# A change to a kernel

A Trainium2 kernel in raw Bass. Each change is traced through the code before it is run; then its result is given, and at the end why.

## The inputs

From the reference program:

~~~python
D_MODEL = 2048
BATCH = 1
SEQ = 256
DEPTH = 1
CHUNK = 64
D_MIX = D_MODEL
N_GROUPS = 4
GROUP_W = D_MIX // N_GROUPS
HEAD_DIM = 64
A_HEADS = GROUP_W // HEAD_DIM
A_HEAD_DIM = HEAD_DIM
A_LORA_W = 64
A_LORA_A = 64
A_LORA_G = 128
A_GN_EPS = A_HEAD_DIM * 1e-5
B_HEADS = GROUP_W // HEAD_DIM
B_HEAD_DIM = HEAD_DIM
IDX_HEADS = 4
IDX_DIM = 64
TOPK_MAX = 256
Q_BLOCK = 128
C_HEADS = GROUP_W // HEAD_DIM
C_HEAD_DIM = HEAD_DIM
LEFT_CHUNKS = 8
REL_CLIP = 256
D_HEADS = GROUP_W // HEAD_DIM
D_KEY_DIM = HEAD_DIM // 2
D_VAL_DIM = HEAD_DIM
RET_GN_EPS = 1e-5
D_FF = 256 * ((8 * D_MODEL // 3 + 255) // 256)
CONV_W = 3
LN_EPS = 1e-5
DEEPNORM_ALPHA = (2 * DEPTH) ** 0.25
DEEPNORM_BETA = (8 * DEPTH) ** -0.25
A_SPLITS = (GROUP_W, GROUP_W, GROUP_W, A_LORA_W, A_LORA_A, A_LORA_G)
B_SPLITS = (GROUP_W, B_HEAD_DIM, B_HEAD_DIM, IDX_HEADS * IDX_DIM, IDX_DIM, IDX_HEADS)
C_SPLITS = (GROUP_W, GROUP_W, GROUP_W)
A_COLS = sum(A_SPLITS)
B_COLS = sum(B_SPLITS)
def setup_inputs(seed: int = 0) -> dict:
    key = jax.random.key(seed)
    ks = iter(jax.random.split(key, 32))
    nrm = lambda shape, scale: jax.random.normal(next(ks), shape, F32) * scale
    L = DEPTH
    return {
        'x': nrm((BATCH, SEQ, D_MODEL), 1.0),
        'c': nrm((BATCH, D_MODEL), 1.0),
        'w_mod': nrm((L, D_MODEL, 6 * D_MODEL), 0.2 * D_MODEL ** -0.5),
        'b_mod': nrm((L, 6 * D_MODEL), 0.01),
        'w_in': nrm((L, D_MODEL, N_IN), D_MODEL ** -0.5),
        'rwkv_mu': jax.random.uniform(next(ks), (L, A_COLS), F32),
        'rwkv_w0': jax.random.uniform(next(ks), (L, GROUP_W), F32, -6.0, 1.0),
        'rwkv_w2': nrm((L, A_LORA_W, GROUP_W), 0.1 * A_LORA_W ** -0.5),
        'rwkv_a0': nrm((L, GROUP_W), 0.1),
        'rwkv_a2': nrm((L, A_LORA_A, GROUP_W), 0.1 * A_LORA_A ** -0.5),
        'rwkv_g2': nrm((L, A_LORA_G, GROUP_W), A_LORA_G ** -0.5),
        'rwkv_kk': 0.85 + nrm((L, GROUP_W), 0.05),
        'rwkv_ka': 1.0 + nrm((L, GROUP_W), 0.05),
        'rwkv_rk': nrm((L, A_HEADS, A_HEAD_DIM), 0.1),
        'rwkv_ln_g': 1.0 + nrm((L, GROUP_W), 0.02),
        'rwkv_ln_b': nrm((L, GROUP_W), 0.02),
        'chunk_rel_bias': nrm((L, C_HEADS, 2 * REL_CLIP + 1), 0.1),
        'w_out': nrm((L, D_MIX, D_MODEL), DEEPNORM_BETA * D_MIX ** -0.5),
        'ln1_g': 1.0 + nrm((L, D_MODEL), 0.02),
        'ln1_b': nrm((L, D_MODEL), 0.02),
        'w_up': nrm((L, D_MODEL, 2 * D_FF), D_MODEL ** -0.5),
        'conv_w': nrm((L, CONV_W, D_FF), CONV_W ** -0.5),
        'conv_b': nrm((L, D_FF), 0.02),
        'w_down': nrm((L, D_FF, D_MODEL), DEEPNORM_BETA * D_FF ** -0.5),
        'ln2_g': 1.0 + nrm((L, D_MODEL), 0.02),
        'ln2_b': nrm((L, D_MODEL), 0.02),
    }
def setup_inputs(seed=0):
    import zlib
    import numpy as np
    out = dict(_drawn_inputs(seed))
    spreads = {}
    factors = {'b_mod': 3.5,
     'rwkv_w2': 8.0,
     'rwkv_a0': 8.0,
     'rwkv_a2': 8.0,
     'rwkv_kk': 8.0,
     'rwkv_ka': 7.767,
     'rwkv_ln_g': 25.128,
     'rwkv_ln_b': 26.469,
     'chunk_rel_bias': 41.836,
     'ln1_g': 2.714,
     'ln1_b': 2.771,
     'conv_b': 8.0,
     'ln2_g': 22.997,
     'ln2_b': 22.07}
    for name, (base, spread) in spreads.items():
        noise = np.random.default_rng([zlib.crc32(name.encode()), seed]).standard_normal(out[name].shape)
        drawn = base * np.exp(spread * noise) if base else spread * noise
        out[name] = jnp.asarray(drawn.astype(out[name].dtype))
    for name, factor in factors.items():
        out[name] = (out[name] * factor).astype(out[name].dtype)
    return out
~~~

## The kernel

This version passes the check below. Parts that the changes do not touch are left out, as marked.

~~~python
import concourse.bass as bass
from concourse import mybir
from contextlib import ExitStack
D, T, P = 2048, 256, 128
KT = D // P
CHUNK, HD = 64, 64
GW = 512
HEADS = GW // HD
D_FF = 256 * ((8 * D // 3 + 255) // 256)
FT = D_FF // P
A_COLS, B_COLS, C_COLS, D_COLS = 3 * GW + 256, GW + 2 * HD + 4 * 64 + 64 + 4, 3 * GW, 2 * 256 + 2 * GW
B0, C0, D0 = A_COLS, A_COLS + B_COLS, A_COLS + B_COLS + C_COLS
# ... lines 13 to 18 left out
RING = 4
AHEAD = 3
FIRST_RING = 8
N_IN_BLOCKS, N_OUT_BLOCKS, N_UP, N_DOWN_BLOCKS = 12, 4, D_FF // 512, 4
CH_IN = KT // 2
CH_DOWN = FT // 2
N0_OUT = N_IN_BLOCKS * CH_IN
N0_UP = N0_OUT + N_OUT_BLOCKS * CH_IN
N0_DOWN = N0_UP + 2 * N_UP * CH_IN
N_ALL = N0_DOWN + N_DOWN_BLOCKS * CH_DOWN
MOD_W = 1024
MOD_PARTS = 6 * D // MOD_W
# ... lines 31 to 33 left out
SH1, SC1, GT1, SH2, SC2, GT2 = (16 * i for i in range(6))
# ... lines 35 to 37 left out
LEVELS = 6
# ... lines 39 to 41 left out
PR = dict(mu=0, w0=14, a0=18, kk=22, ka=26, rk=30, conv_b=34, conv2=34 + FT,
          conv0=128, conv1=128 + FT, ln1_g=128 + 2 * FT, ln1_b=128 + 2 * FT + 16)
# ... lines 44 to 53 left out
K_BLOCK, R_BLOCK, V_BLOCK, QI_BLOCK, LORA = 0, 1, 2, 3, "lora"
# ... lines 55 to 59 left out
        return (b, 4 * g, 4) if b == LORA else (b, 4 * g + 2 * (i in (1, 4, 6)), 2)
    if n < 4 * CH_IN:
        return QI_BLOCK, 4 * (n - GROUPS * GROUP_CHUNKS), 4
    b, j = divmod(n, CH_IN)
    return b, 2 * j, 2
DONE_IN = {23: K_BLOCK, 24: LORA, 26: R_BLOCK, 28: V_BLOCK, 32: QI_BLOCK} | \
# ... lines 66 to 72 stand in the diff
RW_TO = RW_FROM + UNITS * len(RW) // 2
AT_FROM = RW_TO + 2
MIX = [("indexer", i) for i in range(4)] + [("attention", i) for i in range(2 * (HEADS + 2))] + \
      [("retention", i) for i in range(5)] + [("norm", i) for i in range(2)]
FINISH = ["sa0", "state", "rhs1", "y1"]
def rw_stage(n, half):
    k = 2 * (n - RW_FROM) + half
    return (k // len(RW), RW[k % len(RW)]) if 0 <= k < UNITS * len(RW) else (None, "")
def finish_step(n, half):
    u, stage = rw_stage(n, half)
    if u and stage in FINISH:
        return u - 1, FINISH.index(stage)
# ... lines 85 to 108 left out
def step(names, name, u):
    return u * len(names) + names.index(name) + 1
def encoder_layer(nc, x, c, w_mod, b_mod, w_in, rwkv_mu, rwkv_w0, rwkv_w2, rwkv_a0, rwkv_a2, rwkv_g2,
                  rwkv_kk, rwkv_ka, rwkv_rk, rwkv_ln_g, rwkv_ln_b, chunk_rel_bias, w_out, ln1_g, ln1_b,
# ... lines 113 to 117 left out
    def sb(name, shape, off_kb, dt=f32):
        return nc.alloc_sbuf_tensor_at(name, shape, dt, offset=base + int(off_kb * 1024))
# ... lines 120 to 122 left out
    HH = sb("HH", [P, 2, KT, T], 48, f32r)
    HHI, HLO = HH[:, 0, :, :], HH[:, 1, :, :]
    LN2G, LN2B = sb("LN2G", [P, D], 48), sb("LN2B", [P, D], 56)
    GB2, ZT2 = sb("GB2", [P, D], 64), sb("ZT2", [P, 512], 76)
# ... lines 127 to 149 left out
    RH, SA = sb("RH", [P, P], 183), sb("SA", [P, P], 183.5)
    AR, BH, KH = sb("AR", [P, 2, 2, P], 184), sb("BH", [P, T], 186), sb("KH", [P, T], 187)
    RN, SQ = sb("RN", [P, 4, T], 188), sb("SQ", [P, 4, T], 154.25)
    PB, PTB = sb("PB", [P, 2, 384], 147), sb("PTB", [P, 2, 384], 150)
    SC, RL, SEL = sb("SC", [P, 384], 153), sb("RL", [P, 2, T], 154.5), sb("SEL", [P, 384], 156.5, bf16)
    STD, BIA = sb("STD", [P, 2, 384], 157.25), sb("BIA", [P, HEADS, T], 160.25)
# ... lines 156 to 162 stand in the diff
    LN1B = [sb("LN1B0", [P, D // 2], 193), sb("LN1B1", [P, D // 2], 201)]
    ACC2 = [sb("ACC2A", [P, MOD_W], 120), sb("ACC2B", [P, MOD_W], 164)]
    MODR2 = sb("MODR2", [P, RING, MOD_W], 144)
    CFT = sb("CFT", [P, CF_W], 192)
    PCOL, BMC, MC = sb("PCOL", [P, 256], 198), sb("BMC", [P, 96], 199), sb("MC", [P, 96], 199.5)
    SM = sb("SM", [P, 224], 199.875)
# ... lines 169 to 175 left out
    def pc(name, i=0):
        return PCOL[:, PR[name] + i:PR[name] + i + 1]
    def bc(ap, shape):
        return ap.unsqueeze(len(shape) - 1).broadcast_to(shape)
    IDENT, ONES, HEADS2, FLIP = cf("ident"), cf("ones"), cf("heads2"), cf("flip")
# ... lines 181 to 184 left out
    NM, SUM, REC = SM[:, 56:72], SM[:, 72:104], SM[:, 104:120]
# ... lines 186 to 188 left out
    BST, MV = SM[:, 56:104], SM[:, 104:112]
    SCG, SHB, CONV = SM[:, 120:136], SM[:, 136:152], SM[:, 152:168]
    with ExitStack() as ctx:
        def sem(name):
            return ctx.enter_context(nc.semaphore(name))
        GG = ctx.enter_context(nc.psum_tensor("G", [P, 4, 512], f32))
        MM = ctx.enter_context(nc.psum_tensor("M", [P, 4, 512], f32))
        G, M = [GG[:, i, :] for i in range(4)], [MM[:, i, :] for i in range(4)]
        raw_in = [sem(f"raw_in{i}") for i in range(RING)]
        mod_in = [sem(f"mod_in{i}") for i in range(FIRST_RING)]
        hi_done, lo_done = sem("hi_done"), sem("lo_done")
        w_used = sem("w_used")
        evac = [sem("evac_even"), sem("evac_odd")]
        mod_done, mod_sum, mod_col = sem("mod_done"), sem("mod_sum"), sem("mod_col")
        brow_in = sem("brow_in")
        c_in, cf_in, x_in, prow_in = sem("c_in"), sem("cf_in"), sem("x_in"), sem("prow_in")
# ... lines 205 to 211 stand in the diff
        lora_pe, prep_dve, prep_act = sem("lora_pe"), sem("prep_dve"), sem("prep_act")
        lnab_in, vw_act, vw_pe = sem("lnab_in"), sem("vw_act"), sem("vw_pe")
        centred, squared, var_sum, std_done = sem("centred"), sem("squared"), sem("var_sum"), sem("std_done")
        a_gate, a_done = sem("a_gate"), sem("a_done")
        ix_pe, ix_act, ix_dve, sel_done = sem("ix_pe"), sem("ix_act"), sem("ix_dve"), sem("sel_done")
        at_s, at_max, at_exp, at_turn, at_pt, at_pv, at_y = (sem("at_" + n) for n in
                                                            ("s", "max", "exp", "turn", "pt", "pv", "y"))
        ret_s, ret_m, ret_pv, ret_y, d_done = (sem("ret_" + n) for n in ("s", "m", "pv", "y", "done"))
        y_pe, y_hi, y_lo = sem("y_pe"), sem("y_hi"), sem("y_lo")
        gb_dve, gb_pe, gb_act = sem("gb_dve"), sem("gb_pe"), sem("gb_act")
        ln_var, ln_std, zn_done, zn_pe = sem("ln_var"), sem("ln_std"), sem("zn_done"), sem("zn_pe")
        x1_done = sem("x1_done")
        conv_cp, g_pre, g_sig = sem("conv_cp"), sem("g_pre"), sem("g_sig")
        g_low, g_sum, g_conv, g_mul = sem("g_low"), sem("g_sum"), sem("g_conv"), sem("g_mul")
        u_low, u_sum, f_prod, acc2_in = sem("u_low"), sem("u_sum"), sem("f_prod"), sem("acc2_in")
        f_hi, f_lo = sem("f_hi"), sem("f_lo")
        out_ready, out_sent, row0_done = [sem("out_ready0"), sem("out_ready1")], sem("out_sent"), sem("row0_done")
        dve_own, zeroed, evac_lora, rw_flip = sem("dve_own"), sem("zeroed"), sem("evac_lora"), sem("rw_flip")
# ... lines 230 to 233 left out
        EV1 = [EV0[0] + 4, EV0[1] + 4]
# ... lines 235 to 237 left out
        RAW_SHIFT = raw_count(N0_OUT) - 16 * (N0_OUT // RING + 1)
# ... lines 239 to 244 left out
        def pair(b):
            if b == V_BLOCK:
                return M[0], M[1]
            return (M[2],) if b == LORA else (G[2 * (b % 2)], G[2 * (b % 2) + 1])
        def out_pair(b):
# ... lines 250 to 255 stand in the diff
            d, r = dst[:, s, :, :], RAW[:, s, :, :]
            two = lambda lo: r[:, :, lo:lo + 64].unsqueeze(2).broadcast_to((P, 2, 2, 64))
            return [(d[:, :, 0:128].rearrange("p k (a n) -> p k a n", a=2), two(0)),
                    (d[:, :, 128:256].rearrange("p k (a n) -> p k a n", a=2), two(128)),
                    (d[:, :, 256:320], r[:, :, 64:128]), (d[:, :, 320:324], r[:, :, 192:196])]
        block = ctx.enter_context(nc.Block())
        @block.sync
        def _(sp):
# ... lines 264 to 270 left out
            for g, name, src, n in [
# ... lines 272 to 275 left out
                    (1, "conv1", cw(1), FT), (1, "ln1_g", r128(ln1_g), KT), (1, "ln1_b", r128(ln1_b), KT)]:
                r = PR[name] - 128 * g
                sp.dma_start(PROW[r:r + n, g, :], src).then_inc(prow_in, 16)
# ... lines 279 to 281 left out
            cols = {K_BLOCK: [(GW, GW)], LORA: [(3 * GW, 256)], R_BLOCK: [(0, GW)], V_BLOCK: [(2 * GW, GW)],
# ... lines 283 to 289 left out
            for n in range(N0_OUT):
# ... lines 291 to 299 left out
                if n == FIRST_CHUNKS + 5:
                    sp.wait_ge(h_lo, KT)
# ... lines 302 to 312 left out
            with sp.Fori(0, N_OUT_BLOCKS) as b:
                for j in range(CH_IN):
                    sp.wait_ge(lo_done, b * CH_IN + (N0_OUT + j - RING + 1))
                    sp.dma_start(RAW[:, j % RING, :, :], wo[:, 2 * j:2 * j + 2, ds(b * 512, 512)])\
                      .then_inc(raw_in[j % RING], 16)
            with sp.Fori(0, N_UP) as i:
                for j in range(2 * CH_IN):
                    half, jj = divmod(j, CH_IN)
                    sp.wait_ge(lo_done, i * (2 * CH_IN) + (N0_UP + j - RING + 1))
# ... lines 322 to 335 left out
            for n in range(4):
                t, cols = n // 2, slice(n % 2 * (D // 2), (n % 2 + 1) * (D // 2))
                sp.wait_ge(out_ready[t], n % 2 + 1)
                sp.dma_start(ov[:, t, cols], X1[:, t, cols]).then_inc(out_sent, 16)
            sp.wait_ge(out_sent, 64)
        @block.gpsimd
        def _(pool):
# ... lines 343 to 376 left out
            pool.wait_ge(zn_pe, 8)
            pool.wait_ge(zn_done, 4)
            pool.wait_ge(h_lo, 2 * KT)
# ... lines 380 to 389 left out
            pool.dma_start(LN1G[:, :], ln1_g[0, :].partition_broadcast(P)).then_inc(lnp_in, 16)
# ... lines 391 to 394 left out
        def _(act):
            def split_hi(n):
                if n < WHOLE or n >= N_ALL:
                    return
                s = n % RING
                act.wait_ge(raw_in[s], raw_count(n))
                if n >= RING:
                    act.wait_ge(w_used, n - RING + 1)
                if n // CH_IN == 5:
                    for dst, src in dup_views(WHI, s):
                        ins = act.activation(dst, src, ACT.Copy)
                    ins.then_inc(hi_done, 1)
                else:
                    act.activation(WHI[:, s, :, :], RAW[:, s, :, :], ACT.Copy).then_inc(hi_done, 1)
            def split_hi_at(s, groups, n):
                act.wait_ge(raw_in[s], groups * 16 + (RAW_SHIFT + 16))
                act.wait_ge(w_used, n + (1 - RING))
                act.activation(WHI[:, s, :, :], RAW[:, s, :, :], ACT.Copy).then_inc(hi_done, 1)
            act.wait_ge(c_in, 16)
            act.activation(CSG, CCOL, ACT.Sigmoid).then_inc(silu_c, 1)
            act.activation(SM[:, 220:221], CCOL[:, 0:1], ACT.Copy).then_inc(hi_done, WHOLE)
            for g, (dst, n) in enumerate([(PCOL[:, 0:122], 122), (PCOL[:, 128:248], 120), (BMC[:, :], 96)]):
                act.wait_ge(pcol_pe, g + 1)
                act.activation(dst, M[g][:, 0:n], ACT.Copy).then_inc(pcol_done, 1)
            for r in range(8):
                act.wait_ge(xt_pe, r + 1)
                act.activation(XT[:, 2 * r:2 * r + 2, :], G[r % 4][:, :], ACT.Copy).then_inc(xt_act, 1)
            for n in range(AHEAD):
                split_hi(n)
            for kt in range(KT):
# ... lines 425 to 427 left out
                act.wait_ge(h_new, kt + 1)
                act.activation(HHI[:, kt, :], XT[:, kt, :], ACT.Copy).then_inc(h_hi, 1)
            def evac_in(b):
                act.wait_ge(w_used, DONE_AT[b])
                banks = pair(b)
                if b in A_TILES:
                    for i in range(2 * len(banks)):
                        j = A_TILES[b] + i
                        act.activation(PA[:, j, :], banks[i // 2][:, (i % 2) * T:(i % 2) * T + T],
                                       ACT.Copy, scale=OMU[:, j:j + 1]).then_inc(mixed, 1)
                    return
                e = evac[b % 2]
                if b == QI_BLOCK:
                    act.activation(BQI[:, :, :], banks[0][:, :], ACT.Copy).then_inc(e, 1)
                elif b in (4, 6):
                    for i in range(2):
                        act.activation((BQ if b == 4 else CQ)[:, 2 * i:2 * i + 2, :], banks[i][:, :], ACT.Copy,
                                       scale=HD ** -0.5).then_inc(e, 1)
                elif b == 5:
                    act.activation(BK[:, :, :], banks[0][:, :], ACT.Copy).then_inc(e, 1)
                    act.activation(VWT[0:68, :], banks[1][0:68, 0:T], ACT.Copy).then_inc(vw_act, 1)
                elif b == 7:
                    for i in range(2):
                        act.activation(CK[:, 2 * i:2 * i + 2, :], banks[i][:, :], ACT.Copy).then_inc(e, 1)
                elif b in (8, 10):
                    for i in range(2):
                        act.activation((CV if b == 8 else DV)[:, i, :], banks[i][:, :], ACT.Copy).then_inc(e, 1)
# ... lines 455 to 457 left out
            def setup(what):
# ... lines 459 to 468 left out
                elif what == "squares":
                    act.wait_ge(evac[0], EV[K_BLOCK])
                    for u in range(UNITS):
                        act.activation(SQ[:, u, :], PA[:, 4 + u, :], ACT.Square, scale=pc("kk", u)).then_inc(kn_sq, 1)
# ... lines 473 to 486 left out
            def rwkv(u, stage):
                def pe():
                    act.wait_ge(rw_pe, step(RW, stage, u))
                if stage == "turn":
# ... lines 491 to 493 left out
                    act.activation(BON.rearrange("p (c h) -> p c h", c=2)[:, :, 2 * u:2 * u + 2],
                                   M[3][:, 256:260], ACT.Copy).then_inc(rw_act, 1)
# ... lines 496 to 499 left out
                elif stage == "rhs0":
                    pe()
                    act.activation(RH[:, :], M[2][:, 0:128], ACT.Copy).then_inc(rw_act, 1)
                elif stage == "sa0":
                    pe()
                    act.activation(SA[:, :], M[3][:, 0:128], ACT.Copy).then_inc(rw_act, 1)
                elif stage == "state":
                    pe()
                    act.activation(YA[:, 0, u * P:(u + 1) * P], M[0][:, 0:128], ACT.Copy).then_inc(rw_act, 1)
                elif stage == "rhs1":
                    pe()
                    act.activation(RH[:, 0:64], M[2][:, 0:64], ACT.Copy)
                    act.activation(RH[:, 64:128], M[3][:, 0:64], ACT.Copy).then_inc(rw_act, 1)
                    if u + 1 < UNITS:
                        decays(u + 1)
                elif stage == "sa1":
                    pe()
                    act.activation(SA[:, :], M[0][:, 0:128], ACT.Copy).then_inc(rw_act, 1)
                elif stage == "y1":
                    pe()
                    act.activation(YA[:, 1, u * P:u * P + 64], M[2][:, 0:64], ACT.Copy)
                    act.activation(YA[:, 1, u * P + 64:(u + 1) * P], M[3][:, 0:64], ACT.Copy).then_inc(rw_act, 1)
# ... lines 522 to 534 left out
            def attention(g, h):
                if h < HEADS:
# ... lines 537 to 540 left out
                    for t, (a, b) in enumerate([(0, 128), (128, 384)]):
                        k = g * 16 + t * 8 + h
                        ins = act.activation(PB[:, i % 2, a:b], M[i % 2][:, a:b], ACT.Exp,
                                             bias=NM[:, 2 * h + t:2 * h + t + 1], accum_out=SUM[:, k:k + 1])
                    ins.then_inc(at_exp, 1)
                if 1 <= h <= HEADS:
# ... lines 547 to 550 left out
                    act.activation(PTB[:, i % 2, :], M[2][:, 0:384], ACT.Copy).then_inc(at_pt, 1)
            def retention(a):
                if a == 4:
                    act.wait_ge(ret_pv, HEADS)
                    for t in range(2):
                        act.activation(YD[:, t, :], M[2 + t][:, :], ACT.Copy).then_inc(ret_y, 1)
# ... lines 557 to 560 left out
            for n in range(FIRST_CHUNKS, N0_OUT):
                for half in range(2):
                    u, f = due
                    if f in (0, 1):
                        head_norm(f, YA[:, :, u * P:(u + 1) * P], YSU[:, :, :], slice(4 * u, 4 * u + 4), u + 1)
                    if half == 1:
                        split_hi(n + AHEAD)
# ... lines 568 to 583 left out
                if n == DONE_AT[5]:
                    act.wait_ge(vw_pe, 1)
                    act.activation(BVW[:, :, :], G[3][:, 256:512].rearrange("p (t n) -> p t n", t=2)[:, :, 0:68],
                                   ACT.Copy).then_inc(evac[1], 1)
                if n == 10 * CH_IN - 1:
                    act.wait_ge(a_done, 1)
                if n + 1 < N0_OUT and n + 1 in DONE_IN:
                    evac_in(DONE_IN[n + 1])
            def y_tiles(rs):
                for r in rs:
                    act.wait_ge(y_pe, r + 1)
                    act.activation(HHI[:, 2 * r:2 * r + 2, :], M[r % 4][:, :], ACT.Copy).then_inc(y_hi, 1)
# ... lines 596 to 598 left out
            y_tiles((4, 5))
            for n in range(N0_OUT, N0_OUT + 4):
                split_hi(n + AHEAD)
            y_tiles((6, 7))
            for n in range(N0_OUT + 4, N0_OUT + 6):
                split_hi(n + AHEAD)
# ... lines 605 to 619 stand in the diff
                act.wait_ge(f_prod, i + 1)
                act.activation(FHI[:, ds(i * 4, 4), :], GF[:, :, :], ACT.Copy).then_inc(f_hi, 1)
            def up_block(i, early=0):
                for j in range(2 * CH_IN):
                    if j >= early:
                        split_hi_at((j + AHEAD) % RING, i * (2 * CH_IN // RING) + (N0_UP + j + AHEAD) // RING,
                                    i * (2 * CH_IN) + (N0_UP + j + AHEAD))
                    if j == 1 and not early:
                        f_high(i - 1)
                    if j == CH_IN - 1:
                        act.wait_ge(w_used, i * (2 * CH_IN) + (N0_UP + CH_IN))
                        if not early:
                            act.wait_ge(u_sum, i)
                        act.activation(SF[:, :, :], GG[:, :, T:2 * T], ACT.Copy).then_inc(g_low, 1)
                    if j == CH_IN:
# ... lines 635 to 638 left out
                        for k in range(4):
                            act.activation(GF[:, k, :], SUMS[:, k, :], ACT.Identity,
                                           scale=CONV[:, 4 + k:5 + k], bias=CONV[:, k:k + 1]).then_inc(g_pre, 1)
# ... lines 642 to 644 left out
                    if j == 2 * CH_IN - 1:
                        act.wait_ge(g_mul, i + 1)
                        act.wait_ge(w_used, i * (2 * CH_IN) + (N0_UP + 2 * CH_IN))
                        act.activation(SF[:, :, :], MM[:, :, T:2 * T], ACT.Copy).then_inc(u_low, 1)
            up_block(0, len(EARLY))
            with act.Fori(1, N_UP) as i:
                up_block(i)
            for n in range(N0_DOWN, N_ALL):
                split_hi(n + AHEAD)
# ... lines 654 to 656 left out
                if n == N0_DOWN + 2:
                    act.wait_ge(w_used, N0_DOWN)
                    for nb in range(4):
                        act.activation(GB2[:, nb * 512:(nb + 1) * 512], G[nb][:, :], ACT.Identity, bias=ONES[:, 0:1]).then_inc(gb_act, 1)
            for t in range(2):
                act.wait_ge(ln_var, 3 + t)
                act.activation(MV[:, 4 * t + 2:4 * t + 3], MV[:, 4 * t + 1:4 * t + 2], ACT.Sqrt,
                               bias=EPS[:, 0:1]).then_inc(ln_std, 1)
        @block.vector
        def _(dve):
            own = [0, None]
            def mark(ins):
                own[0] += 1
                return ins.then_inc(dve_own, 1)
            def settle():
                dve.wait_ge(dve_own, own[0] if own[1] is None else own[1] + own[0])
            def split_lo(n):
                if n < WHOLE or n >= N_ALL:
                    return
                s = n % RING
                dve.wait_ge(hi_done, n + 1)
                if n // CH_IN == 5:
                    for (dst, src), (h, _) in zip(dup_views(WLO, s), dup_views(WHI, s)):
                        ins = dve.tensor_tensor(dst, src, h.bitcast(f32), ALU.subtract)
                    ins.then_inc(lo_done, 1)
                else:
                    dve.tensor_tensor(WLO[:, s, :, :], RAW[:, s, :, :], WHI[:, s, :, :].bitcast(f32),
                                          ALU.subtract).then_inc(lo_done, 1)
            def split_lo_at(s, n):
                dve.wait_ge(hi_done, n + 1)
                dve.tensor_tensor(WLO[:, s, :, :], RAW[:, s, :, :], WHI[:, s, :, :].bitcast(f32),
                                  ALU.subtract).then_inc(lo_done, 1)
            def mod_add(m, t):
# ... lines 690 to 697 left out
                else:
                    dve.wait_ge(mod_done, q)
                    ins = dve.scalar_tensor_tensor(a, w, ck, a, ALU.mult, ALU.add)
                ins.then_inc(mod_done, 1)
            def mod_cols(m):
                dve.wait_ge(mod_sum, m + 1)
                if m < GROUPS:
                    two = lambda a: a[:, 0:32].rearrange("p (s k) -> p s k", s=2)[:, :, 4 * m:4 * m + 4]
                    dve.tensor_tensor(two(MC), M[3][:, 0:8].rearrange("p (s k) -> p s k", s=2), two(BMC), ALU.add)\
                       .then_inc(mod_col, 1)
                    return
                at = slice(8 * m + 16, 8 * m + 24)
                dve.tensor_tensor(MC[:, at], M[3][:, 0:8], BMC[:, at], ALU.add)\
                   .then_inc(mod_col, 1)
# ... lines 712 to 715 left out
            settle()
            for t in range(KT):
                mod_add(0, t)
            dve.wait_ge(pcol_done, 3)
            mark(dve.tensor_scalar(OMU, PCOL[:, 0:14], -1.0, 1.0, ALU.mult, ALU.add))
            mark(dve.tensor_scalar(BMC[:, SC1:SH2], BMC[:, SC1:SH2], 1.0, None, ALU.add))
            mark(dve.tensor_scalar(BMC[:, SC2:96], BMC[:, SC2:96], 1.0, None, ALU.add))
# ... lines 723 to 729 stand in the diff
                dve.tensor_scalar(XT[:, kt, :], XT[:, kt, :], MC[:, SC1 + kt:SC1 + kt + 1],
                                  MC[:, SH1 + kt:SH1 + kt + 1], ALU.mult, ALU.add).then_inc(h_new, 1)
            for g in range(GROUPS):
                mod_add(g + 1, 0)
                mod_cols(g)
                dve.wait_ge(mod_col, g + 1)
# ... lines 736 to 738 left out
                for kt in range(4 * g, 4 * g + 4):
                    h_split(kt, 0)
                if g == 0:
                    for n in range(AHEAD):
                        split_lo(n)
                if g < GROUPS - 1:
                    for t in range(MODS_BESIDE_H, KT):
                        mod_add(g + 1, t)
                        if t % 2:
                            split_lo(g * GROUP_CHUNKS + t // 2 - 1 + AHEAD)
            def evac_in(b):
                e, banks = evac_lora if b == LORA else evac[b % 2], pair(b)
                if b in A_TILES:
                    for i in range(2 * len(banks)):
                        j = A_TILES[b] + i
                        dve.wait_ge(mixed, MIXED[b] + 2 * (i // 2) + 2)
                        dve.scalar_tensor_tensor(PA[:, j, 1:T], banks[i // 2][:, (i % 2) * T:(i % 2) * T + T - 1],
                                                 pc("mu", j), PA[:, j, 1:T], ALU.mult, ALU.add).then_inc(e, 1)
# ... lines 757 to 765 left out
            def setup(what):
# ... lines 767 to 771 left out
                elif what.startswith("inverse"):
                    settle()
# ... lines 774 to 803 left out
            def rwkv(u, stage):
                def done(ins):
# ... lines 806 to 841 left out
                elif stage.startswith("dx"):
                    pe()
                    last = stage == f"dx{LEVELS}"
# ... lines 845 to 871 left out
            def head_norm(part, y, squares, s, count, eps):
# ... lines 873 to 876 left out
                if part == 0:
# ... lines 878 to 881 left out
                    dve.tensor_tensor(yv, yv, spread(s1), ALU.add).then_inc(centred, 1)
                elif part == 1:
# ... lines 884 to 886 left out
                    dve.tensor_scalar(s2, s2, 1.0 / HD, eps, ALU.mult, ALU.add).then_inc(var_sum, 1)
# ... lines 888 to 920 left out
            def indexer(i):
                if i == 0:
                    dve.wait_ge(evac[1], EV[5])
# ... lines 924 to 932 left out
                dve.scalar_tensor_tensor(sc, RL[:, i % 2, 0:w], W4[:, i:i + 1],
                                         sc if h else CBT[:, CB["band"] + a:CB["band"] + a + w],
                                         ALU.mult, ALU.add).then_inc(ix_dve, 1)
# ... lines 936 to 983 left out
            for n in range(FIRST_CHUNKS, N0_OUT):
                for half in range(2):
# ... lines 986 to 1009 left out
                    if half == 1 and ld:
                        split_lo(n + AHEAD)
# ... lines 1012 to 1019 left out
                if n == N0_OUT - 2:
                    dve.wait_ge(brow_in, 16)
                    dve.wait_ge(mod_done, MODS_IN)
                    dve.tensor_tensor(ACC[0:1, :, :], ACC[0:1, :, :], BROW[0:1, :, :], ALU.add).then_inc(gb_dve, 1)
                if n + 1 < N0_OUT and n + 1 in DONE_IN:
                    evac_in(DONE_IN[n + 1])
            def y_tiles(rs):
                for r in rs:
                    dve.wait_ge(y_hi, r + 1)
                    dve.tensor_tensor(HLO[:, 2 * r:2 * r + 2, :].rearrange("p k n -> p (k n)"), M[r % 4][:, :],
                                      HHI[:, 2 * r:2 * r + 2, :].bitcast(f32).rearrange("p k n -> p (k n)"),
                                      ALU.subtract).then_inc(y_lo, 1)
            y_tiles(range(4))
            norm_d(2)
            evac_in(N_IN_BLOCKS - 1)
            settle()
# ... lines 1036 to 1049 stand in the diff
                        dve.wait_ge(row0_done, 1)
                    else:
                        dve.wait_ge(w_used, N0_OUT + (b + 1) * CH_IN)
                    mark(dve.tensor_tensor(ZT1[:, :], G[2 * (b % 2) + t][:, :], GB1[:, at], ALU.mult))
                    settle()
# ... lines 1055 to 1096 stand in the diff
                dve.wait_ge(u_sum, i + 1)
                dve.wait_ge(g_mul, i + 1)
                dve.tensor_tensor(GF[:, :, :], SUMS[:, :, :], GF[:, :, :], ALU.mult).then_inc(f_prod, 1)
            def f_low(i):
                dve.wait_ge(f_hi, i + 1)
                dve.tensor_tensor(FLO[:, ds(i * 4, 4), :], GF[:, :, :], FHI[:, ds(i * 4, 4), :].bitcast(f32),
                                  ALU.subtract).then_inc(f_lo, 1)
            def up_block(i, mods, early=0):
                own[0], own[1] = n_own, i * OWN_UP
                for j in range(2 * CH_IN):
                    if j >= early:
                        split_lo_at((j + AHEAD) % RING, i * (2 * CH_IN) + (N0_UP + j + AHEAD))
# ... lines 1109 to 1112 left out
                    if mods and j % 2:
# ... lines 1114 to 1118 left out
                        dve.scalar_tensor_tensor(a, MODR2[:, k % RING, :], CC4[:, k // 2:k // 2 + 1], a,
                                                 ALU.mult, ALU.add).then_inc(mod_done, 1)
                    if j == 0:
# ... lines 1122 to 1126 left out
                        for k, name in enumerate(("conv_b", "conv2", "conv1", "conv0")):
                            ins = dve.tensor_copy(CONV[:, 4 * k:4 * k + 4], PCOL[:, ds(i * 4 + PR[name], 4)])
                        ins.then_inc(conv_cp, 1)
                    if j == CH_IN - 1:
# ... lines 1131 to 1133 left out
                        dve.tensor_tensor(SUMS[:, :, :], GG[:, :, 0:T], SF[:, :, :], ALU.add).then_inc(g_sum, 1)
                    if j == CH_IN:
                        dve.wait_ge(conv_cp, i + 1)
                        for k in range(4):
                            dve.wait_ge(g_pre, i * 4 + (k + 1))
                            mark(dve.scalar_tensor_tensor(GF[:, k, 1:T], SUMS[:, k, 0:T - 1], CONV[:, 8 + k:9 + k],
                                                          GF[:, k, 1:T], ALU.mult, ALU.add))
                    if j == CH_IN + 1:
                        settle()
                        for k in range(4):
                            dve.scalar_tensor_tensor(GF[:, k, 2:T], SUMS[:, k, 0:T - 2], CONV[:, 12 + k:13 + k],
                                                     GF[:, k, 2:T], ALU.mult, ALU.add).then_inc(g_conv, 1)
# ... lines 1146 to 1148 left out
                    if j == 2 * CH_IN - 1:
                        dve.wait_ge(u_low, i + 1)
                        dve.tensor_tensor(SUMS[:, :, :], MM[:, :, 0:T], SF[:, :, :], ALU.add).then_inc(u_sum, 1)
# ... lines 1152 to 1159 left out
            def x1_affine(k):
                n, t = k // 2 % 4, k % 2
                cols = slice(n * 512, (n + 1) * 512)
                if k < 8:
                    dve.tensor_tensor(X1[:, t, cols], X1[:, t, cols], LN1G[:, cols], ALU.mult).then_inc(x1_done, 1)
# ... lines 1165 to 1169 left out
            for b in range(N_DOWN_BLOCKS):
# ... lines 1171 to 1185 left out
                for t in range(2):
# ... lines 1187 to 1194 left out
                    mark(dve.bn_stats(BST[:, t * 24 + b * 6:t * 24 + b * 6 + 6], X1[:, t, at])) if b >= 2 else \
                        dve.bn_stats(BST[:, t * 24 + b * 6:t * 24 + b * 6 + 6], X1[:, t, at]).then_inc(evac[b % 2], 1)
            settle()
            dve.wait_ge(evac[1], EV1[1] + 2)
            dve.wait_ge(evac[0], EV1[0] + 2)
# ... lines 1200 to 1203 left out
            dve.wait_ge(ln_var, 4)
            halves = [slice(0, D // 2), slice(D // 2, D)]
            for t in (0, 1):
                for n in range(2):
                    x1 = X1[:, t, halves[n]]
                    mark(dve.scalar_tensor_tensor(x1, x1, mean(t), LN2G[:, halves[n]], ALU.subtract, ALU.mult))
                    if t == 0 and n == 0:
                        for tt in range(2):
                            dve.wait_ge(ln_std, 3 + tt)
# ... lines 1213 to 1217 left out
        def _(pe):
# ... lines 1219 to 1243 left out
            for g, n in enumerate((122, 120, 96)):
                pe.transpose(M[g][:, 0:n], PROW[0:n, g, :], IDENT[0:n, 0:n]).then_inc(pcol_pe, 1)
# ... lines 1246 to 1253 left out
            def first_parts(ms):
                for m in ms:
                    pe.wait_ge(mod_done, (m + 1) * KT)
                    if m:
                        pe.wait_ge(mod_col, m)
                    mod_reduce(m)
            def w_in_half(n, half):
                b, kt, kts = chunk_at(n)
                s, banks = n % RING, pair(b)
                if half == 0:
                    if n < WHOLE:
# ... lines 1265 to 1267 left out
                        pe.wait_ge(h_new, kt + kts)
                    else:
                        pe.wait_ge(lo_done, n + 1)
                        pe.wait_ge(h_lo, KT)
                        if kt == 0:
                            pe.wait_ge(evac[b % 2], EV[b - 2])
# ... lines 1274 to 1291 left out
                first, last = kt == 0, kt == KT - 1
# ... lines 1293 to 1305 left out
            def setup(what):
                if what == "lora":
                    pe.wait_ge(kn_sqrt, 2)
                    pe.wait_ge(evac[0], EV[V_BLOCK])
# ... lines 1310 to 1317 left out
                elif what == "norms":
                    pe.wait_ge(mod_col, 4)
# ... lines 1320 to 1437 left out
            def attention(g, h):
# ... lines 1439 to 1467 left out
                if h >= 2:
# ... lines 1469 to 1471 left out
                    if hh % 4 == 0:
                        pe.wait_ge(at_y, i // 4) if i else pe.wait_ge(mod_col, 8)
# ... lines 1474 to 1479 left out
            def retention(a):
                if a == 0:
# ... lines 1482 to 1484 left out
                    pe.wait_ge(evac[0], EV[10])
                    pe.wait_ge(evac[1], EV[9])
# ... lines 1487 to 1503 left out
            for n in range(N0_OUT):
                if n <= FIRST_CHUNKS and n % GROUP_CHUNKS == 0:
                    first_parts((n // GROUP_CHUNKS,))
                for half in range(2):
# ... lines 1508 to 1514 left out
                    if (n, half) in turns:
# ... lines 1516 to 1519 left out
                        pe.wait_ge(mod_col, m)
# ... lines 1521 to 1542 left out
            def y_tiles(rs):
                for r in rs:
                    if r >= 4:
                        pe.wait_ge(y_lo, r - 3)
                    for q in range(4):
                        kt, t = 2 * r + q // 2, q % 2
                        y = YG[kt // 4][:, t, (kt % 4) * P:(kt % 4 + 1) * P]
                        ins = pe.transpose(M[r % 4][:, q * P:(q + 1) * P], y, IDENT)
                    ins.then_inc(y_pe, 1)
            def w_out_chunks(b, js):
                for j in js:
                    if j == 0:
                        pe.wait_ge(evac[b % 2], EV0[b % 2] + 2 * (b // 2))
                    if b == 0:
                        pe.wait_ge(y_lo, j + 1)
                    pe.wait_ge(lo_done, N0_OUT + b * CH_IN + j + 1)
                    for kk in range(2):
                        kt = 2 * j + kk
                        ins = tm(j % RING, kk, kt, out_pair(b), kt == 0, kt == KT - 1)
                    ins.then_inc(w_used, 1)
# ... lines 1563 to 1565 left out
            w_out_chunks(0, range(4))
            pe.wait_ge(d_done, 1)
            y_tiles((6, 7))
            w_out_chunks(0, (4, 5))
            pe.wait_ge(y_lo, 8)
            pe.wait_ge(gb_dve, 1)
# ... lines 1572 to 1580 stand in the diff
                        ins = tm(j % RING, kk, kt, out_pair(N_OUT_BLOCKS - 1), False, kt == KT - 1, ts=[t])
                    if t == 1:
                        ins.then_inc(w_used, 1)
# ... lines 1584 to 1600 stand in the diff
                    both = banks[i].rearrange("p (a n) -> p a n", a=2)
                    mm(both, wh, HH[:, :, kt, :], start=kt == 0)
                    ins = mm(both[:, 1, :], wl, HHI[:, kt, :], stop=kt == KT - 1)
                return ins
            def up_block(i, first=False):
                for half in range(2):
                    if not first:
                        pe.wait_ge((g_sum, u_sum)[half], i)
                    for j in range(CH_IN):
                        if first:
                            pe.wait_ge(h_lo, KT + 2 * j + 2 if half == 0 else 2 * KT)
                        pe.wait_ge(lo_done, i * (2 * CH_IN) + (N0_UP + half * CH_IN + j + 1))
# ... lines 1613 to 1615 left out
                        if first and half == 0 and j < 3:
                            x_tiles(5 + j)
# ... lines 1618 to 1625 left out
            def down_chunk(i, bb, j, ts=range(2)):
# ... lines 1627 to 1630 left out
                for kk in range(2):
                    kt = 2 * j + kk
                    ins = tm(n % RING, kk, kt, down_pair(bb), kt == 0, kt == FT - 1, FHI, FLO, ts)
                return ins
            for b in range(N_DOWN_BLOCKS):
                i, bb = divmod(b, 2)
                if i:
                    pe.wait_ge(evac[bb], EV1[bb] + 2)
# ... lines 1639 to 1698 left out
~~~

## The check

Each version is built for the chip and then run in the instruction-level simulator with its race detector on. The run must end, and the outputs must be finite and agree with the reference within bounds. A version can fail by a data race, a semaphore race, a deadlock, NaN or inf, wrong values, a read of memory that it has not written, or a refusal by the build. The simulator fills memory that was never written with NaN and refuses most reads of bytes that still belong to an earlier tile.

## Change 1, to the kernel above

~~~diff
--- before.py
+++ after.py
@@ -66,7 +66,8 @@
           {CH_IN * (b + 1): b for b in range(4, N_IN_BLOCKS)}
 DONE_AT = {b: n for n, b in DONE_IN.items()}
 MIXED = {K_BLOCK: 0, LORA: 4, R_BLOCK: 6, V_BLOCK: 10}
-EARLY = [11, 15]
+EARLY = [10, 14]
+ROW1_OUT = RING
 SETUP = {(23, 1): "squares", (24, 1): "norms", (25, 0): "inverse 0", (25, 1): "inverse 1", (26, 1): "inverse 2",
          (27, 1): "inverse 3", (29, 1): "lora", (30, 1): "cumulate", (31, 1): "hats"}
 RW_FROM = 33
@@ -156,7 +157,7 @@
     X0, X1 = sb("X0", [P, 2, D], 176), sb("X1", [P, 2, D], 176)
     YG = [sb(f"Y{g}", [P, 2, GW], 176 + 4 * i) for i, g in enumerate("ABCD")]
     YA, YD = YG[0], YG[3]
-    XT, HTMP = sb("XT", [P, KT, T], 120), sb("HTMP", [P, 4, T], 172)
+    XT, HTMP = sb("XT", [P, KT, T], 120), sb("HTMP", [P, 8, T], 168)
     XR, GB1 = sb("XR", [P, 2, D], 104), sb("GB1", [P, D], 120)
     BROW, ZT1 = sb("BROW", [P, 2, MOD_W], 128), sb("ZT1", [P, 512], 136)
     LN1G = sb("LN1G", [P, D], 168)
@@ -205,7 +206,7 @@
         late_in, lnp_in, ln2_in, bias_in = sem("late_in"), sem("lnp_in"), sem("ln2_in"), sem("bias_in")
         pcol_pe, pcol_done, silu_c = sem("pcol_pe"), sem("pcol_done"), sem("silu_c")
         xt_pe, xt_act = sem("xt_pe"), sem("xt_act")
-        h_new, h_hi, h_lo = sem("h_new"), sem("h_hi"), sem("h_lo")
+        h_new, h_hi, h_lo, h_odd = sem("h_new"), sem("h_hi"), sem("h_lo"), sem("h_odd")
         mixed, gates = sem("mixed"), sem("gates")
         kn_sq, kn_pe, kn_sqrt = sem("kn_sq"), sem("kn_pe"), sem("kn_sqrt")
         rw_pe, rw_act, rw_dve = sem("rw_pe"), sem("rw_act"), sem("rw_dve")
@@ -250,6 +251,8 @@
             return G[2 * (b % 2)], G[2 * (b % 2) + 1]
         def down_pair(b):
             return M[2 * (b % 2)], M[2 * (b % 2) + 1]
+        def pair_of(a, r):
+            return a[:, 2 * r:2 * r + 2, :].rearrange("p k n -> p (k n)")
         def wide(w, s):
             return w[:, s, :, :].rearrange("p k n -> p (k n)").rearrange("p (k n) -> p k n", k=4)
         def dup_views(dst, s):
@@ -605,15 +608,29 @@
             for nb in range(4):
                 act.wait_ge(gb_pe, nb + 1)
                 act.activation(GB1[:, nb * 512:(nb + 1) * 512], M[nb][:, :], ACT.Identity, bias=ONES[:, 0:1]).then_inc(gb_act, 1)
-            for n in range(N0_OUT + 6, N0_UP):
+            for n in range(N0_OUT + 6, N0_UP - AHEAD):
                 split_hi(n + AHEAD)
             for t in range(2):
                 act.wait_ge(ln_var, t + 1)
                 act.activation(MV[:, 4 * t + 2:4 * t + 3], MV[:, 4 * t + 1:4 * t + 2], ACT.Sqrt,
                                bias=EPS[:, 0:1]).then_inc(ln_std, 1)
-            for kt in range(KT):
-                act.wait_ge(h_new, KT + kt + 1)
-                act.activation(HHI[:, kt, :], HTMP[:, kt % 4, :], ACT.Copy).then_inc(h_hi, 1)
+                if t == 0:
+                    for n in range(N0_UP, N0_UP + AHEAD):
+                        split_hi(n)
+            act.wait_ge(h_new, KT + 1)
+            for r in range(1, 8, 2):
+                act.wait_ge(zn_pe, r + 1)
+                if r >= 4:
+                    act.wait_ge(h_lo, KT + 2 * (r - 3))
+                for kt in (2 * r, 2 * r + 1):
+                    ins = act.activation(HTMP[:, kt % 8, :], M[r % 4][:, kt % 2 * T:kt % 2 * T + T], ACT.Identity,
+                                         scale=SCG[:, kt:kt + 1], bias=SHB[:, kt:kt + 1])
+                ins.then_inc(h_odd, 1)
+                act.wait_ge(h_new, KT + (r + 1) // 2)
+                act.activation(pair_of(HHI, r - 1), pair_of(HTMP, (r - 1) % 4), ACT.Copy).then_inc(h_hi, 2)
+                act.wait_ge(h_odd, (r + 1) // 2)
+                act.activation(pair_of(HHI, r), pair_of(HTMP, r % 4), ACT.Copy).then_inc(h_hi, 2)
+                kt = 2 * r
                 if kt in EARLY:
                     split_hi(N0_UP + AHEAD + EARLY.index(kt))
             def f_high(i):
@@ -723,7 +740,7 @@
             settle()
             def h_split(kt, done):
                 dve.wait_ge(h_hi, done + kt + 1)
-                src = HTMP[:, kt % 4, :] if done else XT[:, kt, :]
+                src = XT[:, kt, :]
                 dve.tensor_tensor(HLO[:, kt, :], src, HHI[:, kt, :].bitcast(f32), ALU.subtract).then_inc(h_lo, 1)
             dve.wait_ge(xt_act, 8)
             def h_new_tile(kt):
@@ -1036,14 +1053,31 @@
             dve.wait_ge(evac[1], EV[11])
             dve.tensor_tensor(YD[:, :, :], YD[:, :, :], DG[:, :, :], ALU.mult).then_inc(d_done, 1)
             y_tiles((4, 5))
+            def layer_stats(t):
+                dve.bn_aggr(MV[:, 4 * t:4 * t + 2], BST[:, 24 * t:24 * t + 24]).then_inc(ln_var, 1)
+            def normalise(t, cols):
+                return dve.tensor_scalar(X1[:, t, cols], X1[:, t, cols], MV[:, 4 * t:4 * t + 1],
+                                         MV[:, 4 * t + 3:4 * t + 4], ALU.subtract, ALU.mult)
+            def row_std(t):
+                dve.wait_ge(ln_std, t + 1)
+                mark(dve.reciprocal(MV[:, 4 * t + 3:4 * t + 4], MV[:, 4 * t + 2:4 * t + 3]))
+                settle()
+                for half in range(2):
+                    normalise(t, slice(half * D // 2, (half + 1) * D // 2)).then_inc(zn_done, 1)
             for b in range(N_OUT_BLOCKS):
                 last = b == N_OUT_BLOCKS - 1
-                for j in range(CH_IN - last):
+                for j in range(CH_IN - AHEAD * last):
                     split_lo(N0_OUT + b * CH_IN + j + AHEAD)
                     if b == 0 and j == 3:
                         y_tiles((6, 7))
                 dve.wait_ge(gb_act, 4)
                 dve.wait_ge(lnp_in, 32)
+                if last:
+                    dve.wait_ge(mod_col, 8)
+                    mark(dve.tensor_tensor(SCG, PCOL[:, PR["ln1_g"]:PR["ln1_g"] + KT], MC[:, SC2:SC2 + KT], ALU.mult))
+                    mark(dve.tensor_tensor(SHB, PCOL[:, PR["ln1_b"]:PR["ln1_b"] + KT], MC[:, SC2:SC2 + KT], ALU.mult))
+                    settle()
+                    mark(dve.tensor_tensor(SHB, SHB, MC[:, SH2:SH2 + KT], ALU.add))
                 at = slice(b * 512, (b + 1) * 512)
                 for t in range(2):
                     if last and t == 0:
@@ -1055,42 +1089,39 @@
                     mark(dve.scalar_tensor_tensor(X1[:, t, at], XR[:, t, at], ALPHA, ZT1[:, :], ALU.mult, ALU.add))
                     settle()
                     dve.bn_stats(BST[:, t * 24 + b * 6:t * 24 + b * 6 + 6], X1[:, t, at]).then_inc(evac[b % 2], 1)
-            def layer_stats(t):
-                dve.bn_aggr(MV[:, 4 * t:4 * t + 2], BST[:, 24 * t:24 * t + 24]).then_inc(ln_var, 1)
-            def normalise(t, cols):
-                return dve.tensor_scalar(X1[:, t, cols], X1[:, t, cols], MV[:, 4 * t:4 * t + 1],
-                                         MV[:, 4 * t + 3:4 * t + 4], ALU.subtract, ALU.mult)
-            dve.wait_ge(evac[0], EV1[0])
-            dve.wait_ge(evac[1], EV1[1])
-            for t in range(2):
-                layer_stats(t)
-            dve.wait_ge(mod_col, 8)
-            mark(dve.tensor_tensor(SCG, PCOL[:, PR["ln1_g"]:PR["ln1_g"] + KT], MC[:, SC2:SC2 + KT], ALU.mult))
-            mark(dve.tensor_tensor(SHB, PCOL[:, PR["ln1_b"]:PR["ln1_b"] + KT], MC[:, SC2:SC2 + KT], ALU.mult))
-            settle()
-            mark(dve.tensor_tensor(SHB, SHB, MC[:, SH2:SH2 + KT], ALU.add))
-            for t in range(2):
-                dve.wait_ge(ln_std, t + 1)
-                mark(dve.reciprocal(MV[:, 4 * t + 3:4 * t + 4], MV[:, 4 * t + 2:4 * t + 3]))
-            settle()
-            for half in range(2):
-                for t in range(2):
-                    normalise(t, slice(half * D // 2, (half + 1) * D // 2)).then_inc(zn_done, 1)
-            for kt in range(KT):
-                if kt % 2 == 0:
-                    dve.wait_ge(zn_pe, kt // 2 + 1)
-                if kt >= 4:
-                    dve.wait_ge(h_lo, KT + kt - 3)
-                dve.tensor_scalar(HTMP[:, kt % 4, :], M[kt // 2 % 4][:, (kt % 2) * T:(kt % 2) * T + T],
-                                  SCG[:, kt:kt + 1], SHB[:, kt:kt + 1], ALU.mult, ALU.add).then_inc(h_new, 1)
-                if kt >= 2:
-                    h_split(kt - 2, KT)
-                if kt == 5:
-                    split_lo(N0_UP + AHEAD - 1)
-                if kt in EARLY:
-                    split_lo(N0_UP + AHEAD + EARLY.index(kt))
-            h_split(KT - 2, KT)
-            h_split(KT - 1, KT)
+                    if last:
+                        dve.wait_ge(evac[0], EV1[0])
+                        dve.wait_ge(evac[1], EV1[1] - 1 + t)
+                        layer_stats(t)
+                        if t == 0:
+                            split_lo(N0_UP)
+                        row_std(t)
+            def low_pair(r):
+                dve.wait_ge(h_hi, KT + 2 * r + 2)
+                dve.tensor_tensor(pair_of(HLO, r), pair_of(HTMP, r % 4), pair_of(HHI, r).bitcast(f32), ALU.subtract)                   .then_inc(h_lo, 2)
+            for r in range(0, 8, 2):
+                dve.wait_ge(zn_pe, r + 1)
+                if r >= 4:
+                    dve.wait_ge(h_lo, KT + 2 * (r - 3))
+                for kt in (2 * r, 2 * r + 1):
+                    ins = dve.tensor_scalar(HTMP[:, kt % 8, :], M[r % 4][:, kt % 2 * T:kt % 2 * T + T],
+                                            SCG[:, kt:kt + 1], SHB[:, kt:kt + 1], ALU.mult, ALU.add)
+                ins.then_inc(h_new, 1)
+                if r == 2:
+                    low_pair(0)
+                    split_lo(N0_UP + 1)
+                    low_pair(1)
+                if r == 4:
+                    low_pair(2)
+                    split_lo(N0_UP + 2)
+                    low_pair(3)
+                if r == 6:
+                    split_lo(N0_UP + 3)
+                    low_pair(4)
+                    low_pair(5)
+            split_lo(N0_UP + 4)
+            low_pair(6)
+            low_pair(7)
             OWN_UP = 4
             n_own = own[0]
             def f_product(i):
@@ -1572,9 +1603,9 @@
             gate_rows(M, [ACC[:, 0, :], ACC[:, 1, :]])
             w_out_chunks(0, (6, 7))
             for b in range(1, N_OUT_BLOCKS):
-                w_out_chunks(b, range(CH_IN - 2 * (b == N_OUT_BLOCKS - 1)))
+                w_out_chunks(b, range(CH_IN - ROW1_OUT * (b == N_OUT_BLOCKS - 1)))
             for t in range(2):
-                for j in range(CH_IN - 2, CH_IN):
+                for j in range(CH_IN - ROW1_OUT, CH_IN):
                     pe.wait_ge(lo_done, N0_UP - CH_IN + j + 1)
                     for kk in range(2):
                         kt = 2 * j + kk
@@ -1584,17 +1615,22 @@
                 if t == 0:
                     ins.then_inc(row0_done, 1)
             pe.wait_ge(gb_act, 4)
-            def x_tiles(r):
-                pe.wait_ge(zn_done, 2 + 2 * (r // 4))
+            def x_tiles(r, ts=range(2)):
+                pe.wait_ge(zn_done, ts[-1] * 2 + 1 + r // 4)
                 if r >= 4:
-                    pe.wait_ge(h_new, KT + 2 * (r - 3))
-                for q in range(4):
-                    kt, t = 2 * r + q // 2, q % 2
-                    ins = pe.transpose(M[r % 4][:, q * P:(q + 1) * P], X1[:, t, kt * P:(kt + 1) * P], IDENT)
-                ins.then_inc(zn_pe, 1)
+                    pe.wait_ge(*((h_odd, r // 2 - 1) if r % 2 else (h_new, KT + r // 2 - 1)))
+                for kt in (2 * r, 2 * r + 1):
+                    for t in ts:
+                        q = kt % 2 * 2 + t
+                        ins = pe.transpose(M[r % 4][:, q * P:(q + 1) * P], X1[:, t, kt * P:(kt + 1) * P], IDENT)
+                if ts[-1] == 1:
+                    ins.then_inc(zn_pe, 1)
+            for r in range(4):
+                x_tiles(r, [0])
             pe.wait_ge(evac[1], EV1[1])
-            for r in range(5):
-                x_tiles(r)
+            for r in range(4):
+                x_tiles(r, [1])
+            x_tiles(4)
             def wide_fm(s, kk, kt, banks):
                 for i in range(4):
                     wh, wl = (w[:, s, kk, i * P:(i + 1) * P] for w in (WHI, WLO))
~~~

### Trace

1. The hunks in order.
- `EARLY` becomes [10, 14]; new `ROW1_OUT = RING` = 4.
- `HTMP` grows from [P, 4, T] at 172 to [P, 8, T] at 168.
- New semaphore `h_odd`; new view `pair_of`.
- ACT: the `split_hi` loop ends at `N0_UP - AHEAD`; three splits move after the first Sqrt; ACT writes `HTMP` from `M[1]`, `M[3]` for odd r and copies pairs to `HHI`.
- DVE `h_split` reads only `XT`.
- DVE: `SCG`/`SHB`, `layer_stats`, `row_std` move into the last output block; even r writes `HTMP` from `M[0]`, `M[2]`; `low_pair` writes `HLO`; `split_lo` is re-placed.
- PE: the row-split tail covers 4 chunks; `x_tiles` is split by row; new waits on `zn_done`, `h_odd`, `h_new`.

2. Constants: D_FF = 5632, CH_IN = 8, N0_OUT = 96, N0_UP = 128, KT = 16.

3. Space. `HTMP` is 8 × 256 × 4 = 8192 bytes, 168 to 176 KiB, ending where `X1` starts. The new half, 168 to 172, lies under `LN1G` (168 to 176), which already covered the old `HTMP`. The printed pool lines wait for `h_lo` 2·KT above the `LN1G` load, and `low_pair` brings `h_lo` to 16 + 8 × 2 = 32. Earlier tenants: `BIA` is 8 KiB from 160.25, ending at 168.25, read in attention long before the output blocks. `ACC2B` is 4 KiB from 164 and ends at 168 exactly. `MODR2` ends at 160. No live overlap shows; lines 127 to 149 are left out.

4. Split coverage. ACT: the loop n = 102..124 splits 105..127, then 128..130, then 131 at kt = 10 (r = 5) and 132 at kt = 14 (r = 7). `up_block(0, 2)` starts at j = 2, chunk 133. DVE: blocks 0..2 split 99..122, the last block j = 0..4 splits 123..127, then 128, 129, 130, 131, 132. Every chunk appears once and in order on both engines.

5. Does the wider tail deadlock the ring? PE runs chunks 120..123 whole (`w_used` 124), then row 0 over 124..127, slots 0..3, then row 1, raising `w_used` to 125..128. `split_hi(127)` needs `w_used` 124, given before the tail. `split_hi(128)` needs 125, given in row 1. Run: PE raises `row0_done`; DVE evacuates t = 0, `layer_stats(0)` raises `ln_var`; ACT does Sqrt 0, then 128, 129, 130 at `w_used` 125, 126, 127. The load of chunk 129 needs `lo_done` 126, of 130 needs 127, both already reached. DVE `split_lo(128)`, `row_std(0)`, then t = 1 at `w_used` 128. ACT Sqrt 1 follows `ln_var` 2. The chain advances; slot 0 is rewritten only after row 1 of chunk 124 completes.

6. Statistics waits. `evac[0]` at `EV1[0]` covers blocks 0 and 2. `evac[1]` at `EV1[1] - 1 + t` is the `bn_stats` just issued: three of four increments for t = 0, four for t = 1. `bn_aggr` reads only the `BST` columns of row t. `normalise` reads the mean after `ln_std`, which follows `ln_var`. DVE touches `MV[:, 4:6]` while ACT touches 1:3, disjoint bytes. This holds.

7. `zn_done` order is now t0h0, t0h1, t1h0, t1h1. `x_tiles(r, [0])` waits 1; `[1]` for r < 4 waits 3; full r ≥ 4 waits 2 + 1 + 1 = 4. Tiles r < 4 read columns 0..1023, half 0. The counts fit. Row 0 transposes write `M[0..3]` after `gb_act` 4; readers wait on `zn_pe`, raised only on the row 1 transposes, and the Trainium skill, "TensorE: Matmul & The Clock Gate", states matmuls finish in program order.

8. `SCG`/`SHB` on ACT. The last `SHB` add is marked, and the `settle()` after the `ZT1` multiply covers it before `zn_done` rises. ACT also waits `h_new` 17. Scale and bias as [P, 1] SBUF columns match the `GF` activation, and with a PSUM input they are legal for ScalarE. The writes are ordered before the reads.

9. PSUM reuse. PE r = 4 waits `h_new` 16 + 2 − 1 = 17 (DVE r = 0 read `M[0]`); r = 5 waits `h_odd` 1 (ACT r = 1, `M[1]`); r = 6 waits `h_new` 18; r = 7 waits `h_odd` 2. Each increment sits on the second of two reads on an engine whose queue is strict FIFO according to the Trainium skill, "PSUM — Partial Sum Buffer". DVE reads banks 0, 2 and ACT banks 1, 3, so no bank is shared.

10. `HTMP` reuse. Pair slot is r % 4. DVE r = 4 overwrites slot 0 after `h_lo` 18 = `low_pair(0)`, which followed `h_hi` 18, ACT's read. ACT r = 5 waits `h_lo` 20 = `low_pair(1)`. DVE r = 6 waits 22, ACT r = 7 waits 24 = `low_pair(3)`. Reads: ACT r = 1 waits `h_new` 17 and `h_odd` 1; r = 7 waits `h_new` 20 and `h_odd` 4, its own write guarded by a semaphore. `low_pair(r)` waits `h_hi` 18 + 2r, and that copy followed the producer. Each slot is handed over by an explicit wait.

11. Does the interleave with `up_block(first)` cycle? PE: j = 0 needs `h_lo` 18, `lo_done` 129, then `x_tiles(5)`. DVE: r = 0, r = 2, `low_pair(0)`, split 129, `low_pair(1)`; ACT r = 1 supplies `h_hi` 20. PE j = 1 needs `h_lo` 20, `lo_done` 130, then `x_tiles(6)`. DVE r = 4 (`zn_pe` 5), `low_pair(2)`, split 130, `low_pair(3)` with `h_hi` 24 from ACT r = 3. PE j = 2 needs `h_lo` 22, `lo_done` 131, then `x_tiles(7)`. ACT r = 5 (`zn_pe` 6, `h_lo` 20) gives `h_hi` 28, then `split_hi(131)` at `w_used` 128. DVE r = 6 (`zn_pe` 7), split 131, pairs 4, 5. ACT r = 7 gives `h_hi` 32, then `split_hi(132)` at `w_used` 129. DVE split 132, pairs 6, 7. No wait needs an instruction placed behind it.

12. Increments by two. `h_hi` and `h_lo` now jump 16, 18, … 32. Does any wait name an odd value that lies inside a jump? DVE: 18 + 2r. PE: `KT + 2 * j + 2` and 32. DVE and ACT on `h_lo`: 18, 20, 22, 24. Pool: 32. All even. The Bass notes say compute semaphores can increment by 1, and the passing code carries `then_inc(hi_done, WHOLE)` on an activation, whose value is left out. Each of the two semaphores keeps a single incrementing engine. `h_new` now ends at 20 instead of 32; no printed wait exceeds 20. The pool's `zn_pe` 8 and `zn_done` 4 are still reached.

13. Views. `HHI` is `HH[:, 0]`, so two kt rows are contiguous, 512 elements; `pair_of(HTMP)` likewise. `pair_of(HHI, r).bitcast(f32)` keeps the element size. `HHI` overwrite against PE's `w_out` reads: ACT's copies follow `zn_pe` 2, after all row 1 matmuls. The `own` count rises by the same marks and `n_own` is taken afterwards.

14. Weighing. No fault follows from the printed lines. The riskiest new access is ACT's write of `HTMP` slot 1 at r = 5 over data DVE reads in `low_pair(1)`, closed by `act.wait_ge(h_lo, KT + 2 * (r - 3))`. Residual risk lies in left-out tenants of 168 to 172 KiB and left-out waits on `h_new`. The version is expected to pass.

Verdict before the run: it passes the check (chance of passing: 80 in 100).

### Result

The version passed the check.

## Why change 1 passed

A near version failed with a data race:

~~~text
PsumBankConflict: PSUM bank conflict (core 0): Activation READ(M) and the earlier DVE READ(M) both use PSUM bank 5, partitions 0-31, and nothing orders them: the earlier instruction is DVE instruction #709 and engine Activation is only synchronized with DVE instructions through #708.
[cut]
~~~

From that version to this one (the hunks that bear on the fault; 3 others are left out):

~~~diff
--- before.py
+++ after.py
@@ -617,14 +619,17 @@
                         split_hi(n)
             act.wait_ge(h_new, KT + 1)
-            for kt in range(0, KT, 2):
-                act.wait_ge(zn_pe, kt // 2 + 1)
-                if kt >= 4:
-                    act.wait_ge(h_lo, KT + kt - 2)
-                act.activation(HTMP[:, (kt + 1) % 4, :], M[kt // 2 % 4][:, T:2 * T], ACT.Identity,
-                               scale=SCG[:, kt + 1:kt + 2], bias=SHB[:, kt + 1:kt + 2]).then_inc(h_odd, 1)
-                act.wait_ge(h_new, KT + kt // 2 + 1)
-                act.activation(HHI[:, kt, :], HTMP[:, kt % 4, :], ACT.Copy).then_inc(h_hi, 1)
-                act.wait_ge(h_odd, kt // 2 + 1)
-                act.activation(HHI[:, kt + 1, :], HTMP[:, (kt + 1) % 4, :], ACT.Copy).then_inc(h_hi, 1)
+            for r in range(1, 8, 2):
+                act.wait_ge(zn_pe, r + 1)
+                if r >= 4:
+                    act.wait_ge(h_lo, KT + 2 * (r - 3))
+                for kt in (2 * r, 2 * r + 1):
+                    ins = act.activation(HTMP[:, kt % 8, :], M[r % 4][:, kt % 2 * T:kt % 2 * T + T], ACT.Identity,
+                                         scale=SCG[:, kt:kt + 1], bias=SHB[:, kt:kt + 1])
+                ins.then_inc(h_odd, 1)
+                act.wait_ge(h_new, KT + (r + 1) // 2)
+                act.activation(pair_of(HHI, r - 1), pair_of(HTMP, (r - 1) % 4), ACT.Copy).then_inc(h_hi, 2)
+                act.wait_ge(h_odd, (r + 1) // 2)
+                act.activation(pair_of(HHI, r), pair_of(HTMP, r % 4), ACT.Copy).then_inc(h_hi, 2)
+                kt = 2 * r
                 if kt in EARLY:
                     split_hi(N0_UP + AHEAD + EARLY.index(kt))
@@ -1092,19 +1097,30 @@
                             split_lo(N0_UP)
                         row_std(t)
-            for kt in range(0, KT, 2):
-                dve.wait_ge(zn_pe, kt // 2 + 1)
-                if kt >= 4:
-                    dve.wait_ge(h_lo, KT + kt - 3)
-                dve.tensor_scalar(HTMP[:, kt % 4, :], M[kt // 2 % 4][:, 0:T],
-                                  SCG[:, kt:kt + 1], SHB[:, kt:kt + 1], ALU.mult, ALU.add).then_inc(h_new, 1)
-                if kt >= 2:
-                    h_split(kt - 2, KT)
-                    h_split(kt - 1, KT)
-                if kt in (2, 6):
-                    split_lo(N0_UP + 1 + kt // 6)
-                if kt in EARLY:
-                    split_lo(N0_UP + AHEAD + EARLY.index(kt))
-            h_split(KT - 2, KT)
-            h_split(KT - 1, KT)
+            def low_pair(r):
+                dve.wait_ge(h_hi, KT + 2 * r + 2)
+                dve.tensor_tensor(pair_of(HLO, r), pair_of(HTMP, r % 4), pair_of(HHI, r).bitcast(f32), ALU.subtract)                   .then_inc(h_lo, 2)
+            for r in range(0, 8, 2):
+                dve.wait_ge(zn_pe, r + 1)
+                if r >= 4:
+                    dve.wait_ge(h_lo, KT + 2 * (r - 3))
+                for kt in (2 * r, 2 * r + 1):
+                    ins = dve.tensor_scalar(HTMP[:, kt % 8, :], M[r % 4][:, kt % 2 * T:kt % 2 * T + T],
+                                            SCG[:, kt:kt + 1], SHB[:, kt:kt + 1], ALU.mult, ALU.add)
+                ins.then_inc(h_new, 1)
+                if r == 2:
+                    low_pair(0)
+                    split_lo(N0_UP + 1)
+                    low_pair(1)
+                if r == 4:
+                    low_pair(2)
+                    split_lo(N0_UP + 2)
+                    low_pair(3)
+                if r == 6:
+                    split_lo(N0_UP + 3)
+                    low_pair(4)
+                    low_pair(5)
+            split_lo(N0_UP + 4)
+            low_pair(6)
+            low_pair(7)
             OWN_UP = 4
             n_own = own[0]
@@ -1603,6 +1619,5 @@
                 pe.wait_ge(zn_done, ts[-1] * 2 + 1 + r // 4)
                 if r >= 4:
-                    pe.wait_ge(h_new, KT + r - 3)
-                    pe.wait_ge(h_odd, r - 3)
+                    pe.wait_ge(*((h_odd, r // 2 - 1) if r % 2 else (h_new, KT + r // 2 - 1)))
                 for kt in (2 * r, 2 * r + 1):
                     for t in ts:
~~~

The easiest place to break was sharing the evacuation of `M` between ACT and DVE. The rule comes from the Trainium skill, "PSUM — Partial Sum Buffer": two engines on one bank × quadrant collide, reads against reads and disjoint columns included. The message agrees with it.

The near version split each bank by columns. DVE read `M[kt // 2 % 4][:, 0:T]` and ACT read `M[kt // 2 % 4][:, T:2 * T]`, both released by the same `zn_pe` count. At kt = 0, `act.wait_ge(h_new, KT + 1)` put ACT behind DVE's read of `M[0]`. At kt = 2, ACT had seen only `h_new` 17, and its wait for 18 came after its own PSUM read. Bank 5 is likely `M[1]`, behind the four banks of `G`. Likely #708 is DVE's kt = 0 read and #709 its kt = 2 read.

This version splits by bank. `for r in range(0, 8, 2)` gives DVE `M[0]` and `M[2]`, and `for r in range(1, 8, 2)` gives ACT `M[1]` and `M[3]`. Each engine reads both halves of `M[r % 4]`. Before rewriting a bank, PE waits on its one reader: `h_new` 17 and 18 for r = 4 and 6, `h_odd` 1 and 2 for r = 5 and 7. A chip run: not run.

The trace in hindsight. Step 9 decided it: separate banks per engine and PE's four reuse waits, all recounted correct. Step 14 ranked the `HTMP` slot as riskiest; the near version broke on bank sharing instead.

Step 6, "DVE touches `MV[:, 4:6]` while ACT touches 1:3", is false but harmless: `row_std(0)` waits `ln_std` 1 before `layer_stats(1)`, so they never overlap.

Step 8 likened scale and bias to those of the `GF` activation, whose input is `SUMS`, defined in left-out lines. Steps 3 and 12 rested on left-out tenants, waits and `WHOLE`. The pass settles those doubts and the increments by 2 for the simulator only.

To carry over. When PSUM evacuation is divided between ScalarE and VectorE, check that the two share no bank × quadrant, or that something, such as a semaphore wait, orders every shared one on every trip. Disjoint columns of one bank do not separate two reads, and a wait before the loop covers only the reads up to the increment it waits for, in the near version the first trip's.
